# A change to a kernel

A Trainium2 kernel in raw Bass. Each change is traced through the code before it is run; then its result is given, and at the end why.

## The inputs

From the reference program:

~~~python
D_MODEL = 1024
BATCH = 1
SEQ = 128
DEPTH = 2
DEC_BATCH = 1
DEC_SEQ = 128
PAST_LEN = 128
GRID_W = 64
HEAD_DIM = 64
ROPE_THETA = 10000.0
ROPE_FREQS = HEAD_DIM // 4
Q_BLOCK = 128
RMS_EPS = 1e-6
N_EVEN = (DEPTH + 1) // 2
N_ODD = DEPTH // 2
A_Q_HEADS = 8
A_KV_HEADS = 2
A_GROUP = A_Q_HEADS // A_KV_HEADS
B_HEADS = 4
B_V_DIM = 2 * HEAD_DIM
A_Q_W = A_Q_HEADS * HEAD_DIM
A_KV_W = A_KV_HEADS * HEAD_DIM
B_QK_W = B_HEADS * 2 * HEAD_DIM
B_V_W = B_HEADS * B_V_DIM
AB_IN = A_Q_W + 2 * A_KV_W + 2 * B_QK_W + B_V_W
AB_OUT = A_Q_W + B_V_W
AB_SPLITS = (A_Q_W, A_Q_W + A_KV_W, A_Q_W + 2 * A_KV_W, A_Q_W + 2 * A_KV_W + B_QK_W,
             A_Q_W + 2 * A_KV_W + 2 * B_QK_W)
C_HEADS = 16
C_WIDTH = C_HEADS * HEAD_DIM
NA_ROWS = 8
NA_COLS = 16
N_EXPERTS = 16
N_GROUPS = 4
EXPERTS_PER_GROUP = N_EXPERTS // N_GROUPS
TOP_K = 2
D_EXPERT = 1024
kernel_name = 'hybrid_diffusion_prefix_step'
F32 = jnp.float32
~~~

The reference program's inputs, by name, type and shape:

~~~text
x_prompt: float32 [1, 128, 1024]
x_sample: float32 [1, 128, 1024]
cache_a_k: float32 [1, 1, 128, 2, 64]
cache_a_v: float32 [1, 1, 128, 2, 64]
cache_b_k: float32 [1, 1, 128, 4, 2, 64]
cache_b_v: float32 [1, 1, 128, 4, 128]
cache_c_k: float32 [1, 1, 128, 16, 64]
cache_c_v: float32 [1, 1, 128, 16, 64]
c: float32 [1, 1024]
c_ctx: float32 [1024]
w_mod: float32 [2, 1024, 6144]
b_mod: float32 [2, 6144]
norm_mix: float32 [2, 1024]
norm_ffn: float32 [2, 1024]
w_in_ab: float32 [1, 1024, 2304]
w_out_ab: float32 [1, 1024, 1024]
a_q_norm: float32 [1, 64]
a_k_norm: float32 [1, 64]
b_q_norm: float32 [1, 64]
b_k_norm: float32 [1, 64]
lam_q1: float32 [1, 64]
lam_k1: float32 [1, 64]
lam_q2: float32 [1, 64]
lam_k2: float32 [1, 64]
b_subln: float32 [1, 128]
w_in_c: float32 [1, 1024, 3072]
w_out_c: float32 [1, 1024, 1024]
c_q_norm: float32 [1, 64]
c_k_norm: float32 [1, 64]
c_rpb: float32 [1, 16, 15, 31]
w_router: float32 [1024, 16]
b_router: float32 [16]
w_gate: float32 [2, 16, 1024, 1024]
w_up: float32 [2, 16, 1024, 1024]
w_down: float32 [2, 16, 1024, 1024]
~~~

## The kernel

This version passes the check below. Parts that the changes do not touch are left out, as marked.

~~~python
import numpy as np
import concourse.bass as bass
from concourse import mybir
from contextlib import ExitStack
F32 = mybir.dt.float32
I32 = mybir.dt.int32
ALU = mybir.AluOpType
ACT = mybir.ActivationFunctionType
AX = mybir.AxisListType
D = 1024
P = 128
DC = D // P
TT = 2
LAYERS = 2
HD = 64
GRID_W = 64
EPS = 1e-6
# ... lines 18 to 21 left out
NE, NG, EG = 16, 4, 4
# ... lines 23 to 25 left out
UC = 512
SLOTS = 6
CAP = 64
ROUNDS_MAX = TT * P // CAP
PAIRS = NE // 2
# ... lines 31 to 67 left out
    for half, pos in enumerate((np.arange(P) // GRID_W, np.arange(P) % GRID_W)):
# ... lines 69 to 90 left out
FILL = {
    0: {"front": [("in", 0, 1), ("hT", 0, 0), ("in", 1, 1), ("in", 2, 1), ("in", 3, 1)],
        "head": [("mod", 0, 1, 0), ("in", 4, 1), ("mod", 0, 1, 1), ("in", 0, 0), ("mod", 0, 1, 2), ("in", 1, 0)],
        "keys": [("mod", 0, 1, 3), ("in", 2, 0)],
        "scores": [("mod", 0, 2, 0), ("in", 3, 0), ("mod", 0, 2, 1)],
        0: [("in", 4, 0), ("modT", 1)],
        1: [("T", 0), ("mod", 0, 2, 2), ("mod", 0, 2, 3)],
        2: [("modT", 2), ("mod", 1, 0, 0), ("mod", 1, 0, 1)],
        3: [("mod", 1, 0, 2), ("oT", 1), ("mod", 1, 0, 3)],
        4: [("wo", 0, 1), ("nextT", 0)],
        5: [("wo", 1, 1)],
        (6,): [("mod", 1, 1, 0)],
        6: [("oT", 0)],
        (7,): [("mod", 1, 1, 1)],
        7: [("hT", 1, 1), ("wo", 0, 0), ("rt", 1), ("hk", 1), ("woh", 0), ("woh", 1), ("rc",), ("xT",), ("mod", 1, 1, 2),
            ("rt", 0), ("hT", 1, 0), ("mod", 1, 1, 3), ("hk", 0), ("pos",), ("nextT", 1)]},
    1: {"front": [("in", 0, 1), ("hT", 0, 0), ("in", 1, 1), ("in", 2, 1), ("in", 3, 1)],
        "head": [("in", 0, 0), ("in", 1, 0)],
# ... lines 109 to 117 stand in the diff
        (7,): [("modT", 2)],
        7: [("hT", 1, 1), ("wo", 0, 0), ("woh", 0), ("woh", 1), ("rt", 1), ("xT",), ("hkh", 1, 0),
            ("rt", 0), ("hT", 1, 0), ("hkh", 1, 1), ("hk", 0), ("pos",)]}}
def banks_of(l, item):
    kind, rest = item[0], item[1:]
    if kind == "mod":
# ... lines 124 to 128 left out
    if kind == "T":
        return [("T", l, rest[0], i) for i in range(2 + K_JOBS[l, rest[0]])]
    if kind == "hT":
        return [("hT", l) + rest + (h,) for h in range(2)]
# ... lines 133 to 198 left out
        kind = name[0]
# ... lines 200 to 210 left out
def build(nc, a):
    ctx = ExitStack()
    with ctx:
# ... lines 214 to 222 left out
        hT = sb("hT", [P, DC, TT * P])
# ... lines 224 to 242 left out
        ss = sb("ss", [P, 8])
# ... lines 244 to 263 left out
        bank = [ctx.enter_context(nc.psum_tensor(f"bank{i}", [P, 512], F32)) for i in range(8)]
        sums_bank = bank[0]
        def K(name):
            at, n = CONST[name]
            return const[:, at:at + n]
# ... lines 269 to 281 left out
        def xn(kind, t):
            if kind:
                return tmp[:, :, :].rearrange("p u n -> p (u n)")
            return work[:, 11264 + D * t:11264 + D * (t + 1)]
# ... lines 286 to 341 left out
        half_squares = sem("half_squares")
        shift_ready, shift_taken = sem("shift_logits_ready"), sem("shift_logits_taken")
        chunk_ready = {"act": sem("chunk_modulated_act"), "dve": sem("chunk_modulated_dve")}
        power_asked, power_taken = sem("power_asked"), sem("power_taken")
        ssq_ready, xn_ready, x_ready = sem("ssq_ready"), sem("xn_ready"), sem("x_ready")
# ... lines 347 to 358 left out
        HALVED = [(0, 1, 0), (1, 0, 1), (1, 1, 0)]
# ... lines 360 to 430 left out
        def emptied_by(name):
            return emptied[engine_of[name]], done_at[name]
        def last_bank(t, u):
            return bank[2 + 2 * t + u]
# ... lines 435 to 452 left out
        def _(sp):
# ... lines 454 to 461 left out
            def experts(l):
                m = M[l]
                def load(k, at, to, loaded):
                    w, half = [(a["w_gate"], 0), (a["w_gate"], 1), (a["w_up"], 0), (a["w_up"], 1),
# ... lines 466 to 484 left out
                def load_halves(n, k, turn_of):
                    w, h, order = (a["w_down"], 1, "(h p r) -> h p r") if k else (a["w_gate"], 0, "(p h r) -> h p r")
                    for half in range(2):
                        for e in range(2):
                            o = ring_turn(n, k + e)
                            slot, cols = moe_slot(l, o), slice(2 * D * half, 2 * D * half + (1 if k and half else 2) * D)
# ... lines 491 to 508 left out
                def last_units(n):
# ... lines 510 to 512 left out
                    for i, (k, c0, c1) in enumerate(LAST_PIECES):
                        w, order = (a["w_up"], "(p h r) -> h p r") if k < 8 else (a["w_down"], "(h p r) -> h p r")
                        for e in range(2):
# ... lines 516 to 519 left out
                            cols = slice(D * c0, D * c1)
# ... lines 521 to 533 left out
                def load_kept(e, c, j=None, n=1):
                    src = a["w_down"][l].rearrange("e k n -> (e k n)")[e * D * D:(e + 1) * D * D].rearrange("(h p r) -> h p r", h=2, p=P)[0]
                    if j is None:
                        sp.dma_start(kept_run(e, c, n), src[:, D * c:D * (c + n)]).then_inc(M[l][f"kept_loaded{e}"], 16)
# ... lines 538 to 549 left out
                sp.wait_ge(*emptied_by(("wo", l, 1, 1)))
# ... lines 551 to 558 left out
                for k in range(free, SLOTS):
                    load_first(k)
                    if free_order[l][k - SLOTS] == ("out", l, 0):
# ... lines 562 to 566 left out
                        sp.wait_ge(*emptied_by(("woh", l, 1)))
                        load_kept(1, 0)
                sp.wait_ge(filled, fill(("hT", l, 1, 0, 1)))
# ... lines 570 to 593 left out
                more = sp.value_load(rounds[0:1, 0:1], min_val=0, max_val=ROUNDS_MAX - 1)
# ... lines 595 to 620 left out
            more = experts(0)
            for g in range(N0, len(units)):
                if g < N0 + SLOTS:
                    sp.wait_ge(moe_used[0], more * (PAIRS * MOE_UNITS) + (PAIRS * MOE_UNITS + g - N0 + 1))
# ... lines 625 to 628 left out
            for t, name in ((1, "y_sample"), (0, "y_prompt")):
                for u in range(2):
                    cols = slice(u * UC, (u + 1) * UC)
                    sp.wait_ge(x_ready, 4 * 3 + 2 * (1 - t) + u + 1)
                    sp.dma_start(a[name][:, cols], x[:, t, cols]).then_inc(out_y, 16)
            sp.wait_ge(out_y, 64)
        @block.gpsimd
        def _(pool):
            pool.memset(cond[:, :, :], 0.0).then_inc(cleared, 1)
            pool.memset(gates[:, :, :], 0.0).then_inc(cleared, 1)
            def power(*which):
                v = powers[which]
                pool.wait_ge(power_asked, list(powers).index(which) + 1)
                pool.tensor_tensor(v, v, K("mhalf")[:, 0:v.shape[1]], ALU.pow).then_inc(power_taken, 1)
# ... lines 643 to 666 left out
            def spread_gates(l):
# ... lines 668 to 670 left out
                if l == 1:
                    pool.wait_ge(x_ready, 8)
# ... lines 673 to 677 left out
            for l in range(LAYERS):
# ... lines 679 to 697 left out
                pool.wait_ge(*emptied_by(("qkv", l, IN_UNITS[l] - 1, 0)))
# ... lines 699 to 714 left out
        def _(pe):
            order = iter(range(len(jobs)))
            def bank_free(name):
                k = number[name]
                assert k == next(order), name
                if k >= 7 and k not in after_loop:
                    pe.wait_ge(*emptied_by(jobs[k - 7][0]))
# ... lines 722 to 732 left out
            def mod(l, group, k):
# ... lines 734 to 739 left out
                for r in range(2):
# ... lines 741 to 745 left out
                    for j in range(4):
                        rows, cols = slice(32 * j, 32 * j + 32), w[:, r, :]
                        if 2 * group + j // 2 in (2, 5):
                            out, cols = sums_bank[rows, :], cols[:, UC * j:UC * (j + 1)]
                        else:
                            out = sums_bank[rows, :].rearrange("m (p c) -> m p c", c=4)
                            cols = cols[:, D * (j // 2):D * (j // 2 + 1)].rearrange("p (q c) -> p q c", c=8)[:, :, 4 * (j % 2):4 * (j % 2) + 4]
# ... lines 753 to 755 left out
            def mod_transposed(l, group):
# ... lines 757 to 760 left out
                for c in range(4):
                    ins = pe.transpose(b[:, c * P:(c + 1) * P], m4.rearrange("r (p c) -> r c p", c=4)[:, c, :], K("ident"))
                ins.then_inc(filled, 1)
            def norm(l, kind, t):
                pe.wait_ge(xn_ready, 4 * l + 2 * kind + 2 - t)
                for h in range(2):
                    transposes(("hT", l, kind, t, h), [channels(xn(kind, t), 4 * h + i) for i in range(4)])
                if (l, kind, t) == (1, 1, 0):
                    keep_busy(2)
            def keep_busy(times, where=sums_bank):
                for _ in range(times):
                    pe.matmul(where[:, 0:P], K("ident"), K("ident"), start=True, stop=True)
            def project(l, u, t):
                if ("in", l, u) == APART:
                    pe.wait_ge(gbuf_unit_loaded, 16)
                    w = in_gbuf
                else:
                    w = ring[arrived(("in", l, u))]
                n = unit_cols(("in", l, u))
                b = bank_free(("qkv", l, u, t))
                first = (u, t) == (0, 1)
                for h in range(2):
# ... lines 783 to 793 stand in the diff
                w = ring[arrived(("out", l, u))]
                b = bank_free(("wo", l, u, t))
                pe.wait_ge(*emptied_by(("O", l, t, ORDER[l][-1])))
                if l == 0:
                    pe.wait_ge(*emptied_by(("oT", 0, t)))
                for c in range(DC):
                    ins = pe.matmul(b[:, :], oT(l, t, c), w[:, c, :], start=c == 0, stop=c == DC - 1)
                ins.then_inc(filled, 1)
            def last_out(l, half):
                w, n = ring[arrived(("out", l, 1))], UC // 2
                b = bank_free(("woh", l, half))
                for c in range(DC):
                    ins = pe.matmul(b[:, 0:n], oT(l, 0, c), w[:, c, half * n:(half + 1) * n], start=c == 0, stop=c == DC - 1)
# ... lines 807 to 827 left out
            def scores(l, j):
                t, b = turn(l, j)
                if j % BATCHES == 0:
                    for i in range(2 + K_JOBS[l, t]):
                        pe.wait_ge(*emptied_by(("T", l, t, i)))
# ... lines 833 to 851 left out
            def values(l, j):
# ... lines 853 to 855 left out
                for k in range(pt_jobs(l, t, b)):
                    pe.wait_ge(*emptied_by(("PT", l, t, b, k)))
                if l == 0 and j % BATCHES == 0:
                    pe.wait_ge(*emptied_by(("qkv", 0, 4, t)))
                elif l == 1 and b % 2 == 0:
                    pe.wait_ge(*emptied_by(("qkv", 1, 4 + b // 2, t)))
# ... lines 862 to 884 left out
            def logits(l, t):
# ... lines 886 to 889 left out
                for c in range(DC):
                    if c % 4 == 0:
                        pe.wait_ge(*emptied_by(("hT", l, 1, 1, c // 4) if t else ("xT", l, c // 4)))
# ... lines 893 to 896 left out
            def token_rows(l, t, halves=(0, 1)):
                for h in halves:
                    if (l, t, h) == (1, 0, 1):
                        keep_busy(4)
                    pe.wait_ge(*emptied_by(("hT", l, 1, t, h)))
                    transposes(("hk", l, t, h), [hT[:, 4 * h + i, t * P:(t + 1) * P] for i in range(4)])
            def shift_logits(l):
                pe.wait_ge(*emptied_by(("modT", l, 1)))
                pe.wait_ge(ld_router, 32)
                b = bank_free(("rc", 0)) if l == 0 else sums_bank
                for c in range(DC):
                    ins = pe.matmul(b[:, 0:NE], modc[:, l, 2, 0, c:c + 1].to_broadcast([P, P]), wr[:, c, :], start=c == 0, stop=c == DC - 1)
                ins.then_inc(filled if l == 0 else shift_ready, 1)
            def rows_transposed(l):
                pe.wait_ge(x_ready, 8 * l + 4)
                for h in range(2):
                    transposes(("xT", l, h), [channels(x[:, 0, :], 4 * h + i) for i in range(4)])
            def positions(l):
# ... lines 915 to 919 left out
                pe.matmul(b[:, 16:32], K("ones"), chosen[:, 0, :], start=False, stop=True).then_inc(filled, 1)
                b = bank_free(("count", l))
                pe.matmul(b[:, 0:16], K("ones"), chosen[:, 0, :], start=True, stop=False)
                pe.matmul(b[:, 0:16], K("ones"), chosen[:, 1, :], start=False, stop=True).then_inc(filled, 1)
# ... lines 924 to 951 left out
            def experts(l):
# ... lines 953 to 968 left out
                def scatter(n):
                    for h in range(2):
                        pe.wait_ge(m[f"yd{h}_ready"], n)
                        for t in (1, 0):
                            pe.matmul(bank[4 + 2 * t + h][:, :], GT[:, t, :], yd[:, h * UC:(h + 1) * UC],
                                      start=True, stop=True).then_inc(m["scattered"], 1)
# ... lines 975 to 1033 left out
                                    if (j, c) == (1, 3):
                                        ins.then_inc(moe_used[l], 1)
                            if half_done and (c1, j) == (4, 0):
                                ins.then_inc(half_done, 1)
                def expert_gate_rows(t):
                    pe.wait_ge(gates_taken, 2 * l + 2)
                    for u in range(2):
# ... lines 1041 to 1054 stand in the diff
                        ins = pe.transpose(bank[4 + h][:, c * P:(c + 1) * P], quarter(hid, h, c), K("ident"))
                    ins.then_inc(m["ht_done"], 1)
                last = number["modT", 1, 1] if l == 0 else number["count", 1]
                before, behind = ([jobs[k][0] for k in range(last - 6, last + 1) if (bank_of(jobs[k][0]) is bank[1]) == first] for first in (True, False))
                pe.wait_ge(*emptied_by(before[0]))
                for t in range(TT):
                    for h in range(2):
                        pe.wait_ge(*emptied_by(("hk", l, t, h)))
                pe.sem_inc(moe_used[l], SLOTS + OUTSIDE)
                def gates_transposed(n):
                    pe.wait_ge(m["gates_picked"], n + 1)
                    for t in range(TT):
                        ins = pe.transpose(bank[3][:, t * P:(t + 1) * P], gpick[:, t, :], K("ident"))
                    ins.then_inc(m["gt_done"], 1)
                def pair(n, final=False):
                    if final:
                        scatter(n)
                        gates_transposed(n)
                        pe.wait_ge(m["y_added"], 4 * n + 4)
# ... lines 1074 to 1076 left out
                    if isinstance(n, int) and n == 0:
                        for name in behind:
                            pe.wait_ge(*emptied_by(name))
# ... lines 1080 to 1092 left out
                    if not (isinstance(n, int) and n == 0):
                        pe.wait_ge(m["y_added"], 4 * n + 4)
                    hidden_transposed(n, 0)
                    if not final:
                        gather(n + 1)
                    hidden_transposed(n, 1)
                    if final:
# ... lines 1100 to 1105 stand in the diff
                        product(n, 10, (6, 7), hidT, m["ht_ready"], m["down_half"])
                pe.sem_inc(m["scattered"], 4)
                keep_busy(4 if l else 2)
                gather(0, (0,))
                pair(0)
                pair(1)
                pe.wait_ge(rounds_ready, l + 1)
                more = pe.value_load(rounds[0:1, 0:1], min_val=0, max_val=ROUNDS_MAX - 1)
                pair(2)
                with pe.Fori(3, more * PAIRS + (PAIRS - 1)) as n:
                    pair(n)
                pair(more * PAIRS + (PAIRS - 1), final=True)
# ... lines 1118 to 1120 left out
            for name, rows in ((("vecT",), vecs), (("bT",), bvec)):
                n, b = rows.shape[0], bank_free(name)
                for c in range(DC):
                    ins = pe.transpose(b[:, c * n:(c + 1) * n], channels(rows, c), K("ident")[0:n, 0:n])
                ins.then_inc(filled, 1)
            pe.wait_ge(cond_ready, 1)
            for k in range(4):
                mod(0, 0, k)
            for l in range(LAYERS):
                if l == 1:
                    norm(1, 0, 1)
# ... lines 1132 to 1137 left out
        def _(act):
# ... lines 1139 to 1142 left out
            act.dma_start(bvec, a["b_mod"].rearrange("l (r p) -> (l r) p", p=D)).then_inc(ld_vec, 16)
            act.dma_start(const[:, 0:NFIRST], a["tables"][:, 0:NFIRST]).then_inc(ld_first, 16)
            def mod(l, group):
# ... lines 1146 to 1150 left out
                act.activation(m4[:, :], sums_bank[:, :], ACT.Copy).then_inc(mod_emptied, 1)
            def norm(l, kind, t):
                done = 4 * (2 * l + kind)
                if halved(l, kind, t):
                    for u in range(2):
                        act.wait_ge(x_ready, done - 1 - 2 * t + u)
                        at = t + 4 * u
                        act.activation(xn(kind, t)[:, u * UC:(u + 1) * UC], x[:, t, u * UC:(u + 1) * UC], ACT.Square,
                                       accum_out=ss[:, at:at + 1]).then_inc(half_squares if u == 0 else ssq_ready, 1)
                    return
                act.wait_ge(*((ld_x[t], 16) if done == 0 else (x_ready, done - 2 * t)))
                act.activation(xn(kind, t), x[:, t, :], ACT.Square, accum_out=ss[:, t:t + 1]).then_inc(ssq_ready, 1)
            def modulate(l, kind, t):
# ... lines 1164 to 1166 left out
                for c in range(8 if (kind, t) == (1, 0) else 4):
                    if (kind, t) == (0, 1) and c:
                        ins.then_inc(chunk_ready["act"], 1)
# ... lines 1170 to 1176 left out
            def rows_transposed(l):
                name = ("xT", l, 1)
                act.wait_ge(filled, fill(name))
                act.activation(hT[:, 4:8, 0:P], bank_of(name)[:, :].rearrange("p (c q) -> p c q", c=4), ACT.Copy).then_inc(emptied["act"], 1)
            def router(l, t):
                act.wait_ge(logit_max, TT * l + 2 - t)
                ins = act.activation(sco[:, t, :], bank_of(("rt", l, 1))[:, 0:NE] if t else lg[:, :], ACT.Exp, bias=st2[:, t:t + 1],
                                     accum_out=st2[:, 2 + t:3 + t])
                ins.then_inc(emptied["act"] if t else prompt_scored, 1)
            def token_rows(l, t, halves=(0, 1)):
                act.wait_ge(out_kv[l], 64 if l == 0 else 32)
                for h in halves:
                    name = ("hk", l, t, h)
                    act.wait_ge(filled, fill(name))
                    act.activation(htok(t)[:, h * UC:(h + 1) * UC], bank_of(name)[:, :], ACT.Copy).then_inc(emptied["act"], 1)
            def project(l, u, t):
# ... lines 1193 to 1196 left out
                if m:
                    ins.then_inc(copied, 1)
                    act.wait_ge(copied, squares_of(name))
                    act.activation(b[:, 0:m], b[:, 0:m], ACT.Square).then_inc(squares, 1)
                else:
                    ins.then_inc(emptied["act"], 1)
            def heads_transposed(l, t):
                own = P * t
                for i in range(2 + K_JOBS[l, t]):
# ... lines 1206 to 1223 left out
                    act.activation(dst, src, ACT.Copy).then_inc(emptied["act"], 1)
# ... lines 1225 to 1237 left out
            def probs_transposed(l, j):
# ... lines 1239 to 1241 left out
                for k in range(pt_jobs(l, t, b)):
                    name = ("PT", l, t, b, k)
                    act.wait_ge(filled, fill(name))
                    act.activation(PTs[:, j % 2, k * per:(k + 1) * per, :],
                                   bank_of(name)[:, 0:per * P].rearrange("p (c q) -> p c q", c=per),
                                   ACT.Copy).then_inc(emptied["act"], 1)
            def outputs_transposed(l, t):
                act.wait_ge(filled, fill(("oT", 0, t)))
                act.activation(oT(0, t, 4, 4), bank_of(("oT", 0, t))[:, :], ACT.Copy).then_inc(emptied["act"], 1)
# ... lines 1251 to 1276 left out
            def experts(l):
                m = M[l]
                def gathered(n):
                    for h in range(2):
                        first = isinstance(n, int) and n == 0
                        if first and h == 0:
                            act.wait_ge(m["half_gathered"], 1)
                            act.activation(hgT[:, 0:2, :], bank[0][:, 0:2 * P].rearrange("p (c s) -> p c s", c=2), ACT.Copy).then_inc(m["half_ready"], 1)
                            act.wait_ge(m["gathered"], 1)
                            act.activation(hgT[:, 2:4, :], bank_of(("hT", l, 1, 0, 0))[:, 2 * P:4 * P].rearrange("p (c s) -> p c s", c=2), ACT.Copy).then_inc(m["hg_ready"], 1)
                            continue
                        act.wait_ge(m["gathered"], 2 * n + h + 1)
                        act.activation(hgT[:, 4 * h:4 * h + 4, :], bank[2 if first and h else h][:, :].rearrange("p (c s) -> p c s", c=4),
                                       ACT.Copy).then_inc(m["hg_ready"], 1)
                def hidden_transposed(n, h):
                    act.wait_ge(m["ht_done"], 2 * n + h + 1)
                    act.activation(hidT[:, 4 * h:4 * h + 4, :], bank[4 + h][:, :].rearrange("p (c s) -> p c s", c=4),
                                   ACT.Copy).then_inc(m["ht_ready"], 1)
# ... lines 1295 to 1300 left out
                def pair(n, final=False):
                    act.wait_ge(m["gt_done"], n + 1)
                    act.activation(GT[:, :, :], bank[3][:, 0:2 * P].rearrange("p (t q) -> p t q", t=2),
                                   ACT.Copy).then_inc(m["gt_ready"], 1)
                    if final:
                        for i, (t, u) in enumerate(((1, 0), (1, 1), (0, 0), (0, 1))):
                            act.wait_ge(m["gates_spread"], i + 1)
                            act.activation(gbuf[:, 2 * t + u, :], bank[4 + 2 * t + u][:, :], ACT.Copy).then_inc(m["gates_ready"], 1)
# ... lines 1309 to 1314 left out
                    if not final:
                        act.wait_ge(moe_used[l], used(n, 11))
                        act.activation(yd[:, UC:2 * UC], bank[7][:, :], ACT.Copy).then_inc(m["yd1_ready"], 1)
                gathered(0)
                pair(0)
                pair(1)
                act.wait_ge(rounds_ready, l + 1)
                more = act.value_load(rounds[0:1, 0:1], min_val=0, max_val=ROUNDS_MAX - 1)
                pair(2)
# ... lines 1324 to 1334 stand in the diff
                meanwhile(l, "front")
                if l == 0:
                    act.wait_ge(lam_dot, 1)
                    act.activation(lam[:, 2:4], lam[:, 0:2], ACT.Exp).then_inc(lam_exp, 1)
                attention(l)
                modulate(l, 1, 1)
# ... lines 1341 to 1343 left out
                norm(l, 1, 0)
# ... lines 1345 to 1350 left out
                if l == 0:
                    mod(1, 1)
# ... lines 1353 to 1357 left out
        def _(dve):
            steps = [0]
            def then(ins):
                steps[0] += 1
                ins.then_inc(dve_step, 1)
                dve.wait_ge(dve_step, steps[0])
            def ask(which, n):
                v = powers[which]
                dve.tensor_scalar(v, v, 1.0 / n, EPS, ALU.mult, ALU.add).then_inc(power_asked, 1)
            def taken(which):
                dve.wait_ge(power_taken, list(powers).index(which) + 1)
            def mod(l, group):
# ... lines 1370 to 1389 left out
                if group != 1:
                    dve.wait_ge(*emptied_by(name))
                    dst, g0 = modc[:, l, 1 if group == 0 else 3, :, :], 16 + 8 * group + 8 * l
                    dve.scalar_tensor_tensor(out=dst, in0=dst, scalar=1.0, in1=vT[:, g0:g0 + 8].unsqueeze(1).to_broadcast([P, TT, DC]),
                                             op0=ALU.add, op1=ALU.mult).then_inc(mod_ready, 1)
                if group == 2:
                    dve.wait_ge(mod_ready, 2 * l + 2)
                    dve.wait_ge(ld_router, 32)
                    dve.tensor_tensor(wr0, wr[:, :, :], modc[:, l, 3, 0, :].unsqueeze(2).to_broadcast([P, DC, NE]), ALU.mult).then_inc(router_scaled, 1)
            def norm_asked(l, kind, t):
                if halved(l, kind, t):
                    dve.wait_ge(half_squares, HALVED.index((l, kind, t)) + 1)
                    then(dve.tensor_scalar(ss[:, 2 + t:3 + t], ss[:, t:t + 1], 1.0 / D, EPS, ALU.mult, ALU.add))
                    dve.wait_ge(ssq_ready, 2 * (2 * l + kind) + 2 - t)
                    dve.scalar_tensor_tensor(out=ss[:, t:t + 1], in0=ss[:, 4 + t:5 + t], scalar=1.0 / D, in1=ss[:, 2 + t:3 + t],
                                             op0=ALU.mult, op1=ALU.add).then_inc(power_asked, 1)
                    return
                dve.wait_ge(ssq_ready, 2 * (2 * l + kind) + 2 - t)
                ask(("norm", l, kind, t), D)
            def normed_rows(l, kind, t):
                taken(("norm", l, kind, t))
                dve.tensor_scalar(xn(kind, t), x[:, t, :], ss[:, t:t + 1], None, ALU.mult).then_inc(xn_ready, 1)
            def modulate(l, kind, t):
                dve.wait_ge(mod_ready, 2 * l + kind + 1)
                name = ("hT", l, kind, t, 1)
                dve.wait_ge(filled, fill(name))
                for c in range(4):
                    if (kind, t) == (0, 1) and c:
                        ins.then_inc(chunk_ready["dve"], 1)
                    ins = dve.tensor_scalar(hT[:, 4 + c, t * P:(t + 1) * P], bank_of(name)[:, c * P:(c + 1) * P],
                                            modc[:, l, 2 * kind + 1, t, 4 + c:5 + c], modc[:, l, 2 * kind, t, 4 + c:5 + c],
                                            ALU.mult, ALU.add)
                ins.then_inc(emptied["dve"], 1)
            def prompt_rows(l):
# ... lines 1424 to 1429 left out
                dve.tensor_copy(hT[:, 0:4, 0:P], bank_of(name)[:, :].rearrange("p (c q) -> p c q", c=4)).then_inc(emptied["dve"], 1)
            def largest_logit(l, t):
                name = ("rt", l, t)
                dve.wait_ge(filled, fill(name))
                if t == 0:
                    dve.wait_ge(*(emptied_by(("rc", 0)) if l == 0 else (shift_taken, 1)))
                    dve.scalar_tensor_tensor(out=lg[:, :], in0=bank_of(name)[:, 0:NE], scalar=ss[:, 0:1], in1=rc[:, :],
                                             op0=ALU.mult, op1=ALU.add).then_inc(emptied["dve"], 1)
                    dve.wait_ge(*emptied_by(name))
                then(dve.tensor_reduce(st2[:, t:t + 1], bank_of(name)[:, 0:NE] if t else lg[:, :], AX.X, ALU.max))
                dve.tensor_scalar(st2[:, t:t + 1], st2[:, t:t + 1], -1.0, None, ALU.mult).then_inc(logit_max, 1)
# ... lines 1441 to 1452 left out
            def qk_asked(l, t):
                dve.wait_ge(*emptied_by(("qkv", l, 3, t)))
# ... lines 1455 to 1469 left out
            def rotate():
# ... lines 1471 to 1482 left out
                for lo, n in ROPED:
                    cols = slice(lo, lo + n * HD)
                    ins = dve.tensor_tensor(qkv[1][:, cols], qkv[1][:, cols], rot[:, cols], ALU.add)
                ins.then_inc(normed, 1)
            def mask_bias():
                dve.wait_ge(ld_const, 16)
                dve.wait_ge(ld_bias, 64)
                dve.scalar_tensor_tensor(out=bias, in0=bias, scalar=1.0 / SCALE, in1=K("neg").unsqueeze(1).to_broadcast([P, 16, P]),
                                         op0=ALU.mult, op1=ALU.add).then_inc(bias_masked, 1)
            def maxima(l, j):
                t, b = turn(l, j)
                nk = P * (1 + t)
                if j >= 2:
                    dve.wait_ge(*emptied_by(("S", l) + turn(l, j - 2) + (1,)))
# ... lines 1497 to 1511 left out
                dve.tensor_scalar(nm[:, j % 2, :], nm[:, j % 2, :], SCALE, None, ALU.mult).then_inc(max_ready, 1)
            def shares(l, j):
                t, b = turn(l, j)
                nk, s, r = P * (1 + t), j % 2, rinv[:, j % 2, :]
                dve.wait_ge(*emptied_by(("S", l, t, b, 1)))
# ... lines 1517 to 1536 left out
            def sub_asked(t):
                v = qkv[t][:, 768:1280].rearrange("p (h d) -> p h d", h=4)
                w = qkv[t][:, 0:512].rearrange("p (h d) -> p h d", h=4)
                dve.wait_ge(*emptied_by(("O", 0, t, 3)))
# ... lines 1541 to 1543 left out
            def sub_norm(t):
# ... lines 1545 to 1547 left out
                dve.tensor_tensor(v, v, subg[:, :].unsqueeze(1).to_broadcast([P, 4, 2 * HD]), ALU.mult).then_inc(o_ready, 1)
            def out_project(l, u, t):
                name, k, cols = ("wo", l, u, t), 2 * t + u, slice(u * UC, (u + 1) * UC)
                dve.wait_ge(gate_spread[t], 16 * (l + 1))
                dve.wait_ge(filled, fill(name))
                dve.tensor_tensor(tmp[:, k % 2, :], bank_of(name)[:, :], gbuf[:, k, :], ALU.mult).then_inc(emptied["dve"], 1)
                dve.wait_ge(*emptied_by(name))
                dve.tensor_tensor(x[:, t, cols], x[:, t, cols], tmp[:, k % 2, :], ALU.add).then_inc(x_ready, 1)
            def last_out(l):
                n = UC // 2
                for half in range(2):
                    name, cols = ("woh", l, half), slice(UC + half * n, UC + (half + 1) * n)
                    dve.wait_ge(filled, fill(name))
                    dve.tensor_tensor(tmp[:, 1, half * n:(half + 1) * n], bank_of(name)[:, 0:n], gbuf[:, 1, half * n:(half + 1) * n], ALU.mult).then_inc(emptied["dve"], 1)
                    dve.wait_ge(*emptied_by(name))
                    ins = dve.tensor_tensor(x[:, 0, cols], x[:, 0, cols], tmp[:, 1, half * n:(half + 1) * n], ALU.add)
                ins.then_inc(x_ready, 1)
# ... lines 1565 to 1598 left out
            def beaten(out, values, groups, width):
# ... lines 1600 to 1604 left out
                more, same = both[:, :, :, 0:width], both[:, :, :, width:2 * width]
# ... lines 1606 to 1610 left out
            def router(l):
                flat = lambda v: v[:, :, :].rearrange("p t e -> p (t e)")
                per_token = lambda v: v.unsqueeze(2).to_broadcast([P, TT, NE])
                for t in (1, 0):
                    dve.wait_ge(*(emptied_by(("rt", l, 1)) if t else (prompt_scored, l + 1)))
# ... lines 1616 to 1624 left out
                dve.scalar_tensor_tensor(out=by_group(chosen), in0=cnt8[:, :].unsqueeze(2).to_broadcast([P, TT * NG, EG]), scalar=0.0,
                                         in1=by_group(top), op0=ALU.is_equal, op1=ALU.mult).then_inc(mask_ready, 1)
# ... lines 1627 to 1640 left out
                dve.scalar_tensor_tensor(out=slot_of[:, :, :], in0=b[:, 0:32].rearrange("p (t e) -> p t e", t=TT), scalar=1.0,
                                         in1=chosen[:, :, :], op0=ALU.add, op1=ALU.mult).then_inc(emptied["dve"], 1)
                dve.wait_ge(*emptied_by(name))
            def slots(l):
# ... lines 1645 to 1649 left out
                dve.wait_ge(*emptied_by(name))
                for t in range(TT):
                    ins = dve.tensor_tensor(table(slot_t, t), by_rounds(slot_of[:, t, :]), K("before").rearrange("p (r e) -> p r e", e=NE), ALU.add)
# ... lines 1653 to 1658 left out
            def experts(l):
# ... lines 1660 to 1673 left out
                def first_one_hots():
                    dve.tensor_tensor(pick.rearrange("p t (e s) -> p t e s", e=2), K("iota1").unsqueeze(1).unsqueeze(1).to_broadcast([P, TT, 2, CAP]),
                                      slot_of[:, :, 0:2].unsqueeze(3).to_broadcast([P, TT, 2, CAP]), ALU.is_equal).then_inc(m["picked"], 1)
                def gated(n, h):
                    dve.wait_ge(m["sig_done"], 2 * n + h + 1)
                    half = slice(h * UC, (h + 1) * UC)
                    dve.tensor_tensor(hid[:, half], sg[:, half], bank[h][:, :], ALU.mult).then_inc(m["gate_taken"], 1)
                def hidden(n, h):
                    dve.wait_ge(m["gate_taken"], 2 * n + h + 1)
                    half = slice(h * UC, (h + 1) * UC)
# ... lines 1684 to 1689 left out
                    dve.tensor_tensor(hid[:, half], hid[:, half], bank[2 + h][:, :], ALU.mult).then_inc(m["hid_done"], 1)
                def add_scattered(n):
                    for h in range(2):
                        for t in (1, 0):
                            dve.wait_ge(m["scattered"], 4 * n + (2 * h + 2 - t))
                            cols = slice(h * UC, (h + 1) * UC)
                            dve.tensor_tensor(y[:, t, cols], y[:, t, cols], bank[4 + 2 * t + h][:, :], ALU.add).then_inc(m["y_added"], 1)
                def add_earlier(n):
                    dve.wait_ge(m["y_added"], 4 * n + 4)
                    dve.wait_ge(m["gates_ready"], 4)
                    for u in range(2):
                        for t in range(TT):
# ... lines 1702 to 1714 stand in the diff
                    dve.wait_ge(m["gt_done"], n + 1)
                    if not final:
                        one_hots(n + 1)
                    gated(n, 0)
                    gated(n, 1)
                    hidden(n, 0)
# ... lines 1721 to 1724 left out
                    if final:
                        gate_down(1, 0)
                        dve.wait_ge(moe_used[l], used(n, 11))
                        gate_down(1, 1)
                        return
                    dve.tensor_copy(yd[:, 0:UC], bank[6][:, :]).then_inc(m["yd0_ready"], 1)
                    if isinstance(n, int) and n == 0:
                        then(dve.memset(work[:, 1024:3072], 0.0))
                dve.sem_inc(m["y_added"], 4)
# ... lines 1734 to 1737 left out
                if l == 0:
                    mod(1, 1)
                pair(0)
                pair(1)
                more = dve.value_load(rounds[0:1, 0:1], min_val=0, max_val=ROUNDS_MAX - 1)
                pair(2)
                with dve.Fori(3, more * PAIRS + (PAIRS - 1)) as n:
                    pair(n)
# ... lines 1746 to 1760 stand in the diff
                    normed_rows(1, 0, 0)
# ... lines 1762 to 1770 stand in the diff
                                bank_of(name)[:, 0:dst.shape[1]].rearrange("p (c r) -> p c r", c=DC)).then_inc(emptied["dve"], 1)
            dve.wait_ge(sig_ready, 1)
            dve.wait_ge(cleared, 2)
            dve.tensor_tensor(cond[:, :, 0:2].rearrange("p c t -> p t c"), vT[:, 0:16].rearrange("p (t c) -> p t c", t=2),
                              sig[:, :].rearrange("p (t c) -> p t c", t=2), ALU.mult).then_inc(cond_ready, 1)
            for l in range(LAYERS):
                if l == 0:
                    norm_asked(0, 0, 1)
                    normed_rows(0, 0, 1)
                    mod(0, 0)
                    modulate(0, 0, 1)
                    norm_asked(0, 0, 0)
# ... lines 1783 to 1785 left out
                if l == 0:
                    dve.wait_ge(ld_small, 16 * 11)
                    then(dve.tensor_tensor(lamw[:, :, :], lamv[:, 0:4:2, :], lamv[:, 1:4:2, :], ALU.mult))
                    dve.tensor_reduce(lam[:, 0:2], lamw[:, :, :], AX.X, ALU.add).then_inc(lam_dot, 1)
                    then(dve.tensor_scalar(subg[:, :], subg[:, :], 1.0 - LAM_INIT, None, ALU.mult))
                qk_norm(l, 1)
                if l == 0:
                    rotate()
                    dve.wait_ge(lam_exp, 1)
                    then(dve.tensor_tensor(lam[:, 0:1], lam[:, 3:4], lam[:, 2:3], ALU.subtract))
                    then(dve.tensor_scalar(lam[:, 0:1], lam[:, 0:1], -LAM_INIT, None, ALU.add))
# ... lines 1797 to 1835 left out
~~~

## The check

Each version is built for the chip and then run in the instruction-level simulator with its race detector on. The run must end, and the outputs must be finite and agree with the reference within bounds. A version can fail by a data race, a semaphore race, a deadlock, NaN or inf, wrong values, a read of memory that it has not written, or a refusal by the build. The simulator fills memory that was never written with NaN and refuses most reads of bytes that still belong to an earlier tile.

## Change 1, to the kernel above

~~~diff
--- before.py
+++ after.py
@@ -109,9 +109,9 @@
         "keys": [("in", 2, 0), ("in", 3, 0)],
         "scores": [("in", 4, 1), ("in", 4, 0)],
         0: [("mod", 1, 2, 0), ("in", 5, 1)],
-        1: [("T", 0), ("mod", 1, 2, 1), ("in", 5, 0)],
-        2: [("mod", 1, 2, 2)],
-        3: [],
+        1: [("T", 0), ("in", 5, 0)],
+        2: [("mod", 1, 2, 1)],
+        3: [("mod", 1, 2, 2)],
         4: [("wo", 0, 1)],
         5: [("wo", 1, 1)],
         (6,): [("mod", 1, 2, 3)],
@@ -783,11 +783,12 @@
                     if not first:
                         pe.wait_ge(*emptied_by(("hT", l, 0, t, h)))
                 for i in range(DC):
-                    c = 4 * ((i + 1) % 2) + i // 2
+                    half = (i + 1 + l) % 2
+                    c = 4 * half + i // 2
                     if first and i < 6:
-                        pe.wait_ge(chunk_ready[("dve", "act")[i % 2]], 3 * l + i // 2 + 1)
+                        pe.wait_ge(chunk_ready[("act", "dve")[half]], 3 * l + i // 2 + 1)
                     elif first:
-                        pe.wait_ge(*emptied_by(("hT", l, 0, t, (i + 1) % 2)))
+                        pe.wait_ge(*emptied_by(("hT", l, 0, t, half)))
                     ins = pe.matmul(b[:, 0:n], hT[:, c, t * P:(t + 1) * P], w[:, c, 0:n], start=i == 0, stop=i == DC - 1)
                 ins.then_inc(filled, 1)
             def out_project(l, u, t):
@@ -1041,14 +1042,17 @@
                         i = 4 + 2 * u + t
                         pe.matmul(bank[4 + 2 * t + u][:, :], K("selg")[:, i:i + 1].to_broadcast([P, P]), gates[:, l, :],
                                   start=True, stop=True).then_inc(m["gates_spread"], 1)
+                def rows_first(n):
+                    pe.wait_ge(m["y_added"], 4 * n + 5)
+                    for t in (1, 0):
+                        for h in range(2):
+                            pe.matmul(last_bank(t, h)[:, :], K("ident"), x[:, t, h * UC:(h + 1) * UC], start=True, stop=False)
                 def last_scatter():
                     for t in (1, 0):
                         for h in range(2):
                             pe.wait_ge(m["yd_gated"], 3 - 2 * t + h)
                             pe.matmul(last_bank(t, h)[:, :], GT[:, t, :], ydg[t][:, h * UC:(h + 1) * UC],
-                                      start=True, stop=True).then_inc(m["scattered"], 1)
-                        if (l, t) == (0, 1):
-                            shift_logits(1)
+                                      start=False, stop=True).then_inc(m["scattered"], 1)
                 def hidden_transposed(n, h):
                     pe.wait_ge(m["hid_done"], 2 * n + h + 1)
                     for c in range(4):
@@ -1100,6 +1104,9 @@
                         pe.wait_ge(m["ht_ready"], 2 * n + 1)
                         last_product(n, 8, (6, 7), hidT, None)
                         pe.wait_ge(m["ht_ready"], 2 * n + 2)
+                        if l == 0:
+                            shift_logits(1)
+                        rows_first(n)
                         last_product(n, 10, (6, 7), hidT, m["down_half"])
                     else:
                         product(n, 8, (6, 7), hidT, m["ht_ready"])
@@ -1324,11 +1331,22 @@
                 with act.Fori(3, more * PAIRS + (PAIRS - 1)) as n:
                     pair(n)
                 pair(more * PAIRS + (PAIRS - 1), final=True)
+                end = more * PAIRS + PAIRS
+                if l == 0:
+                    for u in range(2):
+                        act.wait_ge(m["scattered"], 4 * end + u + 1)
+                        act.activation(xn(0, 1)[:, u * UC:(u + 1) * UC], last_bank(1, u)[:, :], ACT.Square,
+                                       accum_out=ss[:, 1 + 4 * u:2 + 4 * u]).then_inc(half_squares if u == 0 else ssq_ready, 1)
+                else:
+                    for t in (1, 0):
+                        for u in range(2):
+                            act.wait_ge(m["scattered"], 4 * end + 2 * (1 - t) + u + 1)
+                            act.activation(x[:, t, u * UC:(u + 1) * UC], last_bank(t, u)[:, :], ACT.Copy).then_inc(x_ready, 1)
             act.wait_ge(*emptied_by(("vecT",)))
             act.activation(sig[:, :], vT[:, 0:16], ACT.Sigmoid).then_inc(sig_ready, 1)
             for l in range(LAYERS):
-                norm(l, 0, 1)
                 if l == 0:
+                    norm(0, 0, 1)
                     mod(0, 0)
                 modulate(l, 0, 1)
                 norm(l, 0, 0)
@@ -1702,13 +1720,13 @@
                             cols = slice(u * UC, (u + 1) * UC)
                             then(dve.tensor_tensor(tmp[:, t, :], y[:, t, cols], gbuf[:, 2 * t + u, :], ALU.mult))
                             ins = dve.tensor_tensor(x[:, t, cols], x[:, t, cols], tmp[:, t, :], ALU.add)
-                    then(ins)
+                    ins.then_inc(m["y_added"], 1)
                 def gate_down(t, u):
                     dve.tensor_tensor(ydg[t][:, u * UC:(u + 1) * UC], bank[6 + u][:, :], gbuf[:, 2 * t + u, :], ALU.mult).then_inc(m["yd_gated"], 1)
-                def add_last(n, t, u):
+                def rows_out(n, t, u):
                     count, cols = 2 * (1 - t) + u + 1, slice(u * UC, (u + 1) * UC)
                     dve.wait_ge(m["scattered"], 4 * n + count)
-                    dve.tensor_tensor(x[:, t, cols], x[:, t, cols], last_bank(t, u)[:, :], ALU.add).then_inc(x_ready, 1)
+                    dve.tensor_copy(x[:, t, cols], last_bank(t, u)[:, :]).then_inc(x_ready, 1)
                 def pair(n, final=False):
                     if not (isinstance(n, int) and n == 0):
                         add_scattered(n)
@@ -1746,15 +1764,16 @@
                 pair(more * PAIRS + (PAIRS - 1), final=True)
                 end = more * PAIRS + PAIRS
                 if l == 0:
-                    add_last(end, 1, 0)
-                    add_last(end, 1, 1)
                     gate_down(0, 0)
+                    gate_down(0, 1)
+                    rows_out(end, 1, 0)
                     norm_asked(1, 0, 1)
-                    gate_down(0, 1)
+                    rows_out(end, 1, 1)
+                    dve.wait_ge(x_ready, 4 + 2)
                     normed_rows(1, 0, 1)
-                    add_last(end, 0, 0)
+                    rows_out(end, 0, 0)
                     modulate(1, 0, 1)
-                    add_last(end, 0, 1)
+                    rows_out(end, 0, 1)
                     dve.wait_ge(shift_ready, 1)
                     dve.tensor_copy(rc[:, :], sums_bank[:, 0:NE]).then_inc(shift_taken, 1)
                     norm_asked(1, 0, 0)
@@ -1762,9 +1781,6 @@
                 else:
                     gate_down(0, 0)
                     gate_down(0, 1)
-                    for t in (1, 0):
-                        for u in range(2):
-                            add_last(end, t, u)
             for name, dst in ((("vecT",), vT), (("bT",), bT)):
                 dve.wait_ge(filled, fill(name))
                 dve.tensor_copy(dst[:, :].rearrange("p (r c) -> p c r", c=DC),
~~~

### Trace

1. Hunks in order.
 - FILL layer 1: `("mod", 1, 2, 1)` moves to slot 2, `("mod", 1, 2, 2)` to slot 3.
 - `project`: chunk order depends on `l`; `hT`, `chunk_ready`.
 - New `rows_first`: PE reads `x`, writes `last_bank(t, h)`, waits on `y_added`.
 - `last_scatter`: `start=False`; `shift_logits(1)` leaves.
 - Final pair: `shift_logits(1)` and `rows_first(n)` before product 10.
 - ACT tail of `experts`: layer 0 squares `last_bank(1, u)` into `xn(0, 1)`; layer 1 copies banks to `x` and increments `x_ready`.
 - ACT loop: `norm` runs only for layer 0.
 - DVE `add_earlier`: the last add increments `y_added`.
 - DVE `add_last` becomes `rows_out`, a copy.
 - DVE layer 0 tail reordered; layer 1 tail drops its adds.

2. FILL. Does an accumulation in `sums_bank` get disturbed? The four parts of mod (1, 2) still run in order, from slot 0 to `(6,)`. No item enters or leaves that span; only `("in", 5, 0)` now precedes part 1. The code that turns FILL into ring order is left out, so nothing further is read into it.

3. `project`. For l=0, half = (i+1)%2: i=0 gives half 1, "dve", threshold 1, as before. For l=1, half = i%2: i=0 gives c=0, "act", threshold 3+0+1 = 4; i=5 gives half 1, c=6, "dve", threshold 6. Each engine adds three increments in `modulate(l, 0, 1)`, so layer 1 covers 4, 5, 6. The chunk order 0,4,1,5,2,6,3,7 visits all eight, and i=6, 7 wait on `emptied` of halves 0 and 1. Consistent.

4. `y_added`. The start value is 4 from `dve.sem_inc(m["y_added"], 4)`. For n=0 there is no scatter; the last pair N brings it to 4N+4, and `add_earlier` brings it to 4N+5, exactly what `rows_first` waits for. PE's earlier wait of 4n+4 in the final pair is already met. Could this deadlock? `add_earlier` needs `gates_ready` 4, which ACT gives after `expert_gate_rows`; the placement of both calls is left out. `add_earlier` itself waits on nothing that the printed PE code issues after `rows_first`. No cycle appears in the printed lines.

5. Banks for `rows_first`. `last_bank(t, u)` is `bank[2 + 2 * t + u]`: t=1 uses 4, 5; t=0 uses 2, 3. Banks 4, 5 held hidden transposes; PE waits `ht_ready` 2n+2, so ACT has copied both. Banks 2, 3 held the up product; `hid_done`, awaited inside `hidden_transposed`, shows DVE has read them. The gate spread in 4, 5 was read by ACT before `gates_ready` 4, which precedes `y_added` 4N+5. The following product writes only (6, 7), so `start=False` adds onto rows_first's data: the Trainium skill's PSUM page says a matmul without first_mm accumulates where the bit is set, and the `start=True` write set it on all 512 columns.

6. `shift_logits(1)` now earlier, into bank 0. Bank 0 held the gate product; `gated` read it before `hid_done`, which PE has passed. DVE reads `sums_bank` later behind `shift_ready`. `modT` (1, 1) is emptied by `mod(1, 1)` before DVE's `pair(0)`, so no wait loops back. Closed.

7. `x`. PE reads x in `rows_first`; the writes by `rows_out` or by ACT wait on `scattered`, incremented by later PE matmuls, and matmuls complete in program order. The removed `then(ins)` ordered DVE's own x adds; the new chain DVE → `y_added` → PE → `scattered` covers it. In layer 1, ACT's `x_ready` increments go 13 to 16 in the order t=1, then t=0, matching SP's `4 * 3 + 2 * (1 - t) + u + 1`. DVE's twelfth increment was awaited by PE (8*1+4) before these, so the increments are ordered.

8. Norm statistics, layer 1, t=1. ACT writes `ss` columns 1 and 5, matching `ss[:, t]` and `ss[:, 4 + t]`. `half_squares` index is 2; `ssq_ready` threshold is 2*2+2-1 = 5, after four earlier norms. `normed_rows` waits `power_taken` and `x_ready` 6, after both copies. `xn(0, 1)` is overwritten only after both squares, because `norm_asked` waited on them. Closed.

9. PSUM readers at the end of layer 0. ACT runs `act.wait_ge(m["scattered"], 4 * end + u + 1)`, then Square on `last_bank(1, u)`: bank 4 at 4·end+1, bank 5 at 4·end+2. DVE runs both `gate_down(0, ...)`, then `rows_out(end, 1, 0)`, whose wait is also 4·end+1, and copies the same bank 4, all 128 partitions and 512 columns. Does anything order ACT's bank 4 read against DVE's? DVE's first wait on ACT is `half_squares` inside `norm_asked(1, 0, 1)`, issued after that copy. ACT waits on nothing from DVE here: the old `x_ready` wait in `norm` is bypassed by the hunk. So one increment releases both engines onto bank 4.

10. Bank 5 for comparison. `rows_out(end, 1, 1)` stands behind `norm_asked`, which waits `ssq_ready` 5, the increment of ACT's bank 5 Square. That pair is ordered; only bank 4 is open.

11. Is a read against a read harmless? The Trainium skill's PSUM page says two engines on one bank and quadrant at once collide, ScalarE read with VectorE read included, with wrong data for readers. The old code ordered these: DVE added the bank into `x`, and ACT squared `x` after `x_ready`. DVE may be delayed by `gate_down(0, 0)` and `gate_down(0, 1)`, but PE's wait for `yd_gated` 1 involves only the t=1 part, so that is a matter of timing and not an order.

12. Forecast. Counts, accumulation, and the x handoff hold. The fault is the unordered pair on bank 4 in layer 0, ACT Square against DVE `tensor_copy`. The remaining doubt is whether the detector charges two reads; by the chip rule it is a bank conflict, so a race report is the expected first failure.

Verdict before the run: it fails with a data race (chance of passing: 36 in 100).

### Result

The version failed with a data race.

~~~text
PsumBankConflict: PSUM bank conflict (core 0): Activation READ(bank4) and the earlier DVE READ(bank4) both use PSUM bank 4, partitions 0-31, and nothing orders them: the earlier instruction is DVE instruction #351 and engine Activation is only synchronized with DVE instructions through #347.
Prior Instruction I-5618 : DVE TensorCopy wait:S[scattered0]>=R[DVE_tmp_5615] out=[dt.float32@x_set+1024:[[2048, 128], [1, 512]]] in=[dt.float32@bank4_set:[[512, 128], [1, 512]]]  update:S[x_ready]++1
Current Instruction I-4614 : ACT Activation wait:S[scattered0]>=R[Activation_tmp_4611] out=[dt.float32@work_set+12288:[[15360, 128], [1, 512]], dt.float32@ss_set+1:[[8, 128], [1, 1]]] in=[dt.float32@bank4_set:[[512, 128], [1, 512]], 0, 1, 0] func=ActivationFunctionType.Square  update:S[half_squares]++1
~~~

## Trying a fix

Step 9 already found this fault: the message's DVE TensorCopy #351 is `rows_out(end, 1, 0)`, and its Activation READ(bank4) is the first Square, which updates `half_squares`. Activation's knowledge of DVE stops at #347. The repair must order the pair: `norm_asked(1, 0, 1)` already waits for both Squares.

~~~diff
--- before.py
+++ after.py
@@ -1767,6 +1767,6 @@
                     gate_down(0, 0)
                     gate_down(0, 1)
+                    norm_asked(1, 0, 1)
                     rows_out(end, 1, 0)
-                    norm_asked(1, 0, 1)
                     rows_out(end, 1, 1)
                     dve.wait_ge(x_ready, 4 + 2)
~~~

With the copy behind `norm_asked(1, 0, 1)`, `half_squares` 2 orders the bank 4 Square before it, as `ssq_ready` 5 does for bank 5. The Squares wait only for `scattered`, so no cycle appears; both copies still precede the wait for `x_ready` 6, and no count changes. The residual risk is a fault hidden behind this one, in left-out buffer placements or in the layer 1 tail; that weighs modestly. Chance of passing: 84 in 100.

The patched version passed the check.

The run confirms that issuing `rows_out(end, 1, 0)` after `norm_asked(1, 0, 1)` cures the bank conflict; the patched version was not run on a chip. It adds more order than needed: bank 4 needs only `half_squares` 2, yet its copy now also waits for `ssq_ready` 5 and gives up its overlap with the bank 5 Square. The other hunks passed with it; no run tested them alone.

## Why change 1 failed

The rule that decides the case stands in the Trainium skill's PSUM page: two engines on one bank and quadrant need an order, ScalarE read with VectorE read included. That page measured the error and wrong read data on trn2, so on a chip overlapping reads could end with both.

Before the change, DVE alone read the bank in `add_last`, and ACT squared `x` after `x_ready`.

The trace in hindsight. Step 9 decided it, finding the shared count 4·end+1 and no wait between the readers; step 11 supplied the read-with-read rule. Step 10 cleared bank 5 correctly, since `ssq_ready` 5 precedes `rows_out(end, 1, 1)`.

Step 7's count holds: `8 * l + 4` with l=1 gives 12, the increment that PE awaits before ACT's four.

The result settles the doubt in step 12: the checker charges two reads. Step 4 rested on the left-out placement of `add_earlier` and `expert_gate_rows`; the patched version keeps both and its run ended, which supports it. Step 2 left the ring order open. Step 1 put the ACT loop hunk too broadly: only the `norm(l, 0, 1)` call is now limited to layer 0, while `norm(l, 0, 0)` still runs in both layers. In step 8 the 2 is the awaited count of `half_squares`, not the index: `HALVED.index` gives 1 for `(1, 0, 1)`, and the code adds 1.

To carry over. When a change lets two engines use the same PSUM bank and 32-partition quadrant, reads included, check that a wait, direct or through other engines, orders the two accesses, because one producer increment that releases both does not order them against each other.
